# A change to a kernel

A Trainium2 kernel in raw Bass for eight cores. Each change is traced through the code before it is run; then its result is given, and at the end why.

## The inputs

From the reference program:

~~~python
D_MODEL = 4096
BATCH = 1
SEQ = 8192
DEPTH = 1
PLE_DIM = 256
HEAD_DIM = 64
ATTN_WIDTH = D_MODEL // 2
N_Q_HEADS = ATTN_WIDTH // HEAD_DIM
GQA_GROUP = 8
N_KV_HEADS = N_Q_HEADS // GQA_GROUP
KV_WIDTH = N_KV_HEADS * HEAD_DIM
WINDOW = 128
BLOCK = 128
POOL_WINDOWS = (2, 4, 8, 16)
N_POOL_GROUPS = 4
POOL_WIDTH = D_MODEL // 2
POOL_GROUP_DIM = POOL_WIDTH // N_POOL_GROUPS
IN_WIDTH = ATTN_WIDTH + 2 * KV_WIDTH + POOL_WIDTH + 2 * D_MODEL
D_FF = 11008
CONV_WIDTH = 3
RMS_EPS = 1e-6
MASK_VALUE = -1e30
kernel_name = "hybrid_swa_sink_pool_convffn_ple"
def setup_inputs(seed: int = 0) -> dict:
    key = jax.random.key(seed)
    ks = jax.random.split(key, 24)
    f32 = jnp.float32
    def w(k, shape, fan_in):
        return jax.random.normal(k, shape, f32) * (fan_in ** -0.5)
    def gain(k, n):
        return 1.0 + 0.05 * jax.random.normal(k, (DEPTH, n), f32)
    return {
        "x": jax.random.normal(ks[0], (BATCH, SEQ, D_MODEL), f32),
        "p": jax.random.normal(ks[1], (DEPTH, BATCH, SEQ, PLE_DIM), f32),
        "norm_mix_pre": gain(ks[2], D_MODEL),
        "w_in": w(ks[3], (DEPTH, D_MODEL, IN_WIDTH), D_MODEL),
        "attn_sinks": jax.random.normal(ks[4], (DEPTH, N_Q_HEADS), f32),
        "w_pool": w(ks[5], (DEPTH, N_POOL_GROUPS, POOL_GROUP_DIM, POOL_GROUP_DIM), POOL_GROUP_DIM),
        "pool_scale": 1.0 + 0.1 * jax.random.normal(ks[6], (DEPTH, POOL_WIDTH), f32),
        "w_branch_attn": w(ks[7], (DEPTH, ATTN_WIDTH, D_MODEL), ATTN_WIDTH),
        "w_branch_pool": w(ks[8], (DEPTH, POOL_WIDTH, D_MODEL), POOL_WIDTH),
        "w_out": w(ks[9], (DEPTH, D_MODEL, D_MODEL), D_MODEL),
        "norm_mix_post": gain(ks[10], D_MODEL),
        "norm_ffn_pre": gain(ks[11], D_MODEL),
        "w_up": w(ks[12], (DEPTH, D_MODEL, 2 * D_FF), D_MODEL),
        "conv_w": w(ks[13], (DEPTH, CONV_WIDTH, 2 * D_FF), CONV_WIDTH),
        "conv_b": 0.01 * jax.random.normal(ks[14], (DEPTH, 2 * D_FF), f32),
        "w_down": w(ks[15], (DEPTH, D_FF, D_MODEL), D_FF),
        "norm_ffn_post": gain(ks[16], D_MODEL),
        "norm_ple_gate": gain(ks[17], D_MODEL),
        "w_ple_gate": w(ks[18], (DEPTH, D_MODEL, D_MODEL), D_MODEL),
        "w_ple": w(ks[19], (DEPTH, PLE_DIM, D_MODEL), PLE_DIM),
        "norm_ple_post": gain(ks[20], D_MODEL),
    }
~~~

## The kernel

This version passes the check below. Parts that the changes do not touch are left out, as marked.

~~~python
import numpy as np
from contextlib import ExitStack
import concourse.bass as bass
import concourse.mybir as mybir
from concourse.bass_utils import run_bass_kernel_spmd
F32 = mybir.dt.float32
BF16 = mybir.dt.bfloat16
AF = mybir.ActivationFunctionType
ALU = mybir.AluOpType
D = 4096
NCH = 32
DFF = 11008
NFF = 86
TOK = 1024
NE = 1026
NP = 342
HALO = 134
NH = TOK + HALO
NHP = 386
EO = HALO - 2
T0 = EO - 128
NU = 1044
NUP = 348
UO = EO - 18
KW = T0 + 1280
COL_K, COL_V, COL_U, COL_GA, COL_GP = 2048, 2304, 2560, 4608, 8704
EPS = 1e-6
N_CORES = 8
POOL_WINDOWS = (2, 4, 8, 16)
N_BF = 14
RING0 = 184320
ARENA = RING0 + 2048 * N_BF
NRES = 76
NDIR = 33
XP = 256
XROW = XP + TOK
NSTREAM = NFF - NRES
def kf(ks, f):
    return [(k, f) for k in ks]
K32 = list(range(32))
K16 = list(range(16))
def up_order():
    return list(range(NRES, NFF)) + list(range(NDIR)) + list(range(NDIR, NRES))
# ... lines 44 to 60 left out
P1 = [30, 31] + list(range(22, 30)) + list(range(22))
P2 = list(range(28, 32)) + list(range(28))
# ... lines 63 to 78 left out
    dn = [[(k, 2 * g + j) for k in down_order(g) for j in (0, 1)] for g in range(16)]
# ... lines 80 to 85 left out
BLOCKS = {"wdnh": 4, "wpl0": 6, "wpl": 2}
def nblocks(name):
    return BLOCKS.get(name, 8)
def slab_table():
    seq, at, pos = [], {}, {}
    def seg(key, name, n):
        at.setdefault(key, len(seq))
        p0 = pos.get(name, 0)
        pos[name] = p0 + n
        seq.extend((name, p0 + i) for i in range(n))
# ... lines 96 to 115 left out
    for f in range(2, 32):
        seg(("o", f), "wout", 4)
    for j in range(NFF):
        seg(("up", j), "wup", 8)
    for g in range(14):
        seg(("dn", g), "wdn", 21)
        seg(("dnh", g), "wdnh", 1)
    at[("dn", 14)] = at[("dn", 15)] = len(seq)
    for i in range(21):
        seq.extend([("wdn", 14 * 21 + i), ("wdn", 15 * 21 + i)])
    seq.extend([("wdnh", 14), ("wdnh", 15)])
    seg(("pg", 0), "wg", 12)
    seg(("pl", 0), "wpl0", 1)
    for f in range(3, 32):
        seg(("pg", f), "wg", 4)
        seg(("pl", f), "wpl", 1)
    at["end"] = len(seq)
    return seq, at
def GATE_ORDER(f):
    return ("ga", "ya", "gp", "yp") if f > 0 else ("ga", "gp", "yp", "ya")
def bank_table():
    out, n, alt = {}, [0, 0], [0]
    def put(key, p=None):
        if p is None:
            p = alt[0]
            alt[0] ^= 1
        n[p] += 1
        out[key] = (p, n[p])
    def pool(gi):
        for j in range(4):
            put(("pw", 4 * gi + j))
# ... lines 147 to 170 left out
SLABS, AT = slab_table()
GRP = bank_table()
def end_of(key):
    n = {"k": 4, "u": 4, "pw": 2, "q": 4, "ga": 4, "gp": 4, "ya": 2, "yp": 2, "pg": 4, "pl": 1, "dn": 22, "up": 8,
         "o": 4}[key[0]]
    if key in (("o", 0), ("o", 1)):
        return AT[("o", 0)] + 8
    if key == ("pg", 0):
        return AT[key] + 12
    if key[0] == "dn" and key[1] >= 14:
        return AT[key] + 44
    return AT[key] + n
def third_unit(f, t):
    if f < 2:
        return None
    at_ = {2: 0, 4: 1, 7: 2, 10: 3, 12: 4, 15: 5, 18: 6, 20: 7, 23: 8}
    u = at_.get(12 * (f % 2) + t)
    return None if u is None else 9 * (f // 2 - 1) + u
UNITS = 72
def unit(n):
    u = n % 9
    return n // 9, u // 2, (u % 2 if u < 8 else None)
def down_slab(g, pos):
    if g >= 14:
        return AT[("dn", g)] + 2 * (pos // 4) + g - 14
    return AT[("dn", g)] + pos // 4
# ... lines 197 to 214 left out
    def dies(s):
        return down_slab(15, max(order.index(2 * s), order.index(2 * s + 1))) + 1
# ... lines 217 to 233 left out
def h2_homes():
    r = {i: s for w, i, s, f in pass2_loads() if w == "r"}
    return [43, 44] + [r[2 * m] for m in range(2, 16)]
def last_tenants():
    return {s: (w, i) for w, i, s, f in pass2_loads() if s not in h2_homes()}
def urgent():
    return {f[1] for w, i, s, f in pass2_loads() if f[0] == "st"}
def pass3_slots():
    t = last_tenants()
    order = sorted(t, key=lambda s: (t[s][0] == "x", t[s][1]))
    return order[:8], order[8:]
def after_pass():
    t = last_tenants()
    return [t[s][1] for s in pass3_slots()[0] if t[s][0] == "x"]
def pass3_order():
    t = last_tenants()
    stay = {P2[t[s][1]]: s for s in pass3_slots()[1]}
    have_r = list(range(24, 32))
    first = [c for c in have_r if c in stay]
    second = [c for c in stay if c not in have_r]
    third = [c for c in have_r if c not in stay]
    return first + second + third + [c for c in range(24) if c not in stay], stay
# ... lines 256 to 278 left out
    def put(key, b):
        b = b if b < 38 else b - 5
        if b >= 40:
            n.setdefault(b, (nstream + 45 - b) // 6 if b < 46 else 1)
        n[b] = n.get(b, 0) + 1
        out[key] = (b, 16 * n[b])
# ... lines 285 to 302 left out
LAND = landings()
V_BANK = (6, 7, 0, 1, 2)
def build_nc():
    nc = bass.Bass("TRN2", target_bir_lowering=False, dynamic_dma_scratch_size=4096)
    P = plans()
    uo = up_order()
    do = [down_order(g) for g in range(16)]
    def din(name, shape, dt=F32):
        return nc.dram_tensor(name, list(shape), dt, kind="ExternalInput").ap()
    def dscr(name, shape, dt=F32):
        return nc.dram_tensor(name, list(shape), dt, kind="Internal").ap()
# ... lines 314 to 326 left out
    out_d = nc.dram_tensor("out", [NCH, 128, TOK], F32, kind="ExternalOutput").ap()
# ... lines 328 to 335 left out
    with st:
        def sb(name, shape, dt):
            return st.enter_context(nc.sbuf_tensor("sb_" + name, list(shape), dt))
        def sem(name):
            return st.enter_context(nc.semaphore("s_" + name))
        def sems(name, n):
            return [sem(f"{name}{i}") for i in range(n)]
        arena = sb("arena", [128, ARENA // 2], BF16)
        gains = sb("gains", [128, 6, NCH], F32)
# ... lines 345 to 356 left out
        ps = st.enter_context(nc.psum_tensor("ps", [128, 8, 512], F32))
        def av(off, n, dt):
            nb = n * (4 if dt == F32 else 2)
            assert off % 4 == 0 and nb % 4 == 0 and off + nb <= ARENA, (off, nb)
            v = arena[:, off // 2:(off + nb) // 2]
            return v.bitcast(F32) if dt == F32 else v
        def avs(off, count, n, dt):
            nb = n * (4 if dt == F32 else 2)
            return [av(off + i * nb, n, dt) for i in range(count)]
        wbf = avs(RING0, N_BF, 1024, BF16)
        SZ_H0 = NCH * NH * 2
        SZ_E = NE * 2
        SL = NE * 4
        h0 = avs(0, NCH, NH, BF16)
        O_AT = SZ_H0
        at = avs(O_AT, 16, NE, BF16)
        O_PO = O_AT + 16 * SZ_E
        po = avs(O_PO, 16, NE, BF16)
        O_T = O_PO + 16 * SZ_E
        kd = avs(O_T, 4, KW, BF16)
        O_V = O_T + 4 * KW * 2
        vt = avs(O_V, 10, 576, BF16)
        vtall = av(O_V, 5760, BF16)
        O_E = O_V + 10 * 1152
# ... lines 381 to 384 left out
        O_SG = O_E + 6208 + 8192
        SGA = [av(O_T, NE, F32), av(O_V, NE, F32)]
        SGP = [av(O_SG, NE, F32), av(O_V + 4104, NE, F32)]
        MST = avs(O_E, 2, NE, BF16)
# ... lines 389 to 400 left out
        O_S = NCH * SZ_E
# ... lines 402 to 405 left out
        sq1 = avs(O_S + 27 * SL, 2, TOK, BF16)
        h1p = avs(0, NCH, NE, BF16)
# ... lines 408 to 410 left out
        O_AH = NRES * 2048
# ... lines 412 to 421 left out
        h2p = [av(4096 * h2_homes()[i // 2] + 2048 * (i % 2), TOK, BF16) for i in range(NCH)]
        sq2 = avs(41 * 4096, 2, TOK, BF16)
        SG = [slot[38], slot[39]]
# ... lines 425 to 427 left out
        pTt = avs(40 * 4096, 2, TOK, BF16)
# ... lines 429 to 431 left out
        X1 = {i: slot1[s] for part in L1 for w, i, s, f in part if w == "x"}
        RR1 = {i: rs1[P1[i] % 8] for i in range(2, 10)}
        RR1.update({i: (late1[s - 28] if s >= 28 else slot1[s]) for part in L1 for w, i, s, f in part if w == "r"})
        X2 = {i: slot[s] for w, i, s, f in L2 if w == "x"}
# ... lines 436 to 443 left out
        s_p = sems("p_in", 2)
# ... lines 445 to 458 left out
        s_pe = sem("slab_used")
# ... lines 460 to 467 left out
        s_sqrt = sem("sqrt_act")
# ... lines 469 to 478 left out
        s_h = sem("h_act")
        s_gelu = sem("gelu_act")
        s_const = sem("const_dve")
        s_h0 = sem("h0_dve")
        s_rstd = sem("rstd_dve")
        s_kd = sem("kd_dve")
        s_hacc = sem("head_acc_dve")
        s_rstdT = sem("rstd_tokens_dve")
        s_mx = sem("mx_dve")
        s_msk = sem("mask_dve")
        s_at = sem("at_dve")
        s_qf = sem("third_read")
        s_mgd = sem("merged_dve")
        s_x = sem("x_dve")
        s_lx = sem("x1_dve")
        s_conv_done = sem("conv_dve")
        s_prod = sem("prod_dve")
        s_r3 = sem("r3_dve")
        s_chain = sem("chain_dve")
        s_acc = sem("acc_dve")
        s_free = sems("set_read", 2)
        s_pair = sems("pair_read", 4)
        def s3(ap):
            return ap.rearrange("p (h n) -> p h n", h=3)
        def s2(ap):
            return ap.rearrange("p (h n) -> p h n", h=2)
        def set_done(e, key):
            p, n = GRP[key]
            e.wait_ge(s_free[p], n)
        def bank3(key):
            return 3 * GRP[key][0]
        def psum3(key, w=NP):
            return ps[:, bank3(key):bank3(key) + 3, 0:w]
        PAIR, npair = {}, [0, 0, 0, 0]
        def put_pair(key, q):
            npair[q] += 1
            PAIR[key] = (q, npair[q])
# ... lines 516 to 526 left out
        def psum2(key):
            q = PAIR[key][0]
            return ps[:, 2 * q:2 * q + 2, :]
        def pair_done(e, key):
            q, n = PAIR[key]
            e.wait_ge(s_pair[q], n)
        stream = [(g, k) for g in range(15) for k in do[g] if k >= NRES]
        def landed(e, key):
            b, n = LAND[key]
            e.wait_ge(s_in[b], n)
# ... lines 537 to 539 left out
        XST = {key: (n % 10, 16 * (n // 10 + 1)) for n, key in enumerate(xorder)}
        LST = {c: (c % 4, 16 * (c // 4 + 1 + (c % 4 < 2))) for c in range(30)}
        R3ST = {f: (f % 8, 16 * (f // 8 + 1 + (4 if f % 8 < 6 else 3))) for f in range(24)}
        def x_stored(e, p, i):
            b, n = XST[(p, i)]
            e.wait_ge(s_xst[b], n)
# ... lines 546 to 548 left out
        def stored_a(e, i):
            q, n = a_stored[i]
            e.wait_ge(s_ao[q], n)
        def up_index(i):
            return uo.index(i)
        def tensor(t):
            def slab(s):
                t.wait_ge(s_w[s % N_BF], 16 * (s // N_BF + 1))
                return wbf[s % N_BF]
            def take(key):
                p, n = GRP[key]
                if n > 1:
                    t.wait_ge(s_free[p], n - 1)
                return 3 * p
            def take_pair(key):
                q, n = PAIR[key]
                if n > 1:
                    t.wait_ge(s_pair[q], n - 1)
                return 2 * q
            def chunk(s0, ns, b0, npc, pw, rhs, before=None):
                for i in range(ns):
                    w = slab(s0 + i)
                    nb = nblocks(SLABS[s0 + i][0])
                    for q in range(nb):
                        k = 8 * i + q
                        if before is not None:
                            before(k)
                        for h in range(npc):
                            mm = t.matmul(out=ps[:, b0 + h, 0:pw], lhsT=w[:, q * 128:(q + 1) * 128], rhs=rhs(k, h),
                                          start=(k == 0), stop=(k == 8 * ns - 9 + nb))
                    mm.then_inc(s_pe, 1)
                    yield i
            def run(steps):
                for _ in steps:
                    pass
# ... lines 584 to 595 left out
                def kq(kt, h, dst, q0, w):
                    return t.matmul(out=dst, lhsT=kd[j][64 * h:64 * h + 64, T0 + 128 * kt:T0 + 128 * kt + 128],
                                    rhs=atall[64 * h:64 * h + 64, 2 * p:2 * p + 2, q0:q0 + w], start=True, stop=True)
# ... lines 599 to 614 left out
                def v1(kt, h):
                    o = 128 * j + (0 if h else 64)
                    return vt[kt][:, o:o + 128]
# ... lines 618 to 635 left out
            def attention(n):
                if n is None:
                    return
                if n >= 2:
                    values(n - 2)
                if n < UNITS and unit(n)[2] != 1:
                    scores(n)
# ... lines 643 to 710 left out
            for f in range(16):
                if f == 0:
                    t.wait_ge(s_sqrt, 1)
                if f == 1:
                    t.wait_ge(s_kd, 4)
# ... lines 716 to 720 left out
            def rhs_e(k, h):
                return h0[k][:, EO + h * NP:EO + (h + 1) * NP]
# ... lines 723 to 776 left out
                          skip_group_check=True)
            mm.then_inc(s_penorm, 1)
            bu = [bank3(("up", 0, 0)), bank3(("up", 0, 1))]
            take(("up", 0, 0))
            take(("up", 0, 1))
            t.wait_ge(s_sqrt, 2)
            for i in range(8):
                w = slab(AT[("up", 0)] + i)
                for q in range(8):
                    n, j = 4 * i + q // 2, q % 2
                    if j == 0:
                        t.wait_ge(s_halo, 1 if n < 16 else 3)
                        t.wait_ge(s_h, 2 * n + 1)
                    if n == 0:
                        t.wait_ge(s_x, j + 1)
                    for h in range(3):
                        mm = t.matmul(out=ps[:, bu[j] + h, 0:NP], lhsT=w[:, q * 128:(q + 1) * 128],
                                      rhs=h1p[n][:, h * NP:(h + 1) * NP], start=(n == 0), stop=(n == 31))
                    if q == 7:
                        mm.then_inc(s_pe, 1)
                    if j == 1:
                        t.wait_ge(s_h, 2 * n + 2)
                        for h in range(2):
                            mm = t.matmul(out=ps[:, 6 + h, :], lhsT=ones_b[:], rhs=sq1[n % 2][:, h * 512:(h + 1) * 512],
                                          start=(n == 0), stop=(n == 31))
# ... lines 802 to 858 left out
            pair_done(t, ("d", 28))
            for h in range(2):
                mm = t.matmul(out=ps[:, h, :], lhsT=ones_f[:], rhs=acce[:, h * 512:(h + 1) * 512], start=True, stop=True)
            mm.then_inc(s_penorm, 1)
            t.wait_ge(s_sqrt, 4)
            for f in range(3):
                take_pair(("g", f))
            for i in range(12):
                w = slab(AT[("pg", 0)] + i)
                for q in range(8):
                    n, f = (8 * i + q) // 3, (8 * i + q) % 3
                    if f == 0:
                        t.wait_ge(s_h, 64 + 2 * n + 1)
                    if n == 0 and f > 0:
                        t.wait_ge(s_x, 33 + f)
                    for h in range(2):
                        mm = t.matmul(out=ps[:, 2 * f + h, :], lhsT=w[:, q * 128:(q + 1) * 128],
                                      rhs=h2p[n][:, h * 512:(h + 1) * 512], start=(n == 0), stop=(n == 31))
                    if q == 7:
                        mm.then_inc(s_pe, 1)
                    if f == 2:
                        if n == 0:
                            t.wait_ge(s_x, 36)
                        t.wait_ge(s_h, 64 + 2 * n + 2)
                        for h in range(2):
                            mm = t.matmul(out=ps[:, 6 + h, :], lhsT=ones_b[:], rhs=sq2[n % 2][:, h * 512:(h + 1) * 512],
                                          start=(n == 0), stop=(n == 31))
                        mm.then_inc(s_pesq, 1)
            t.wait_ge(s_sqrt, 5)
            for q in range(2):
                t.wait_ge(s_p[q], 16)
            w = slab(AT[("pl", 0)])
            for f in range(3):
                b0 = take_pair(("p", f))
                for k in range(2):
                    q = 2 * f + k
                    for h in range(2):
                        mm = t.matmul(out=ps[:, b0 + h, :], lhsT=w[:, q * 128:(q + 1) * 128],
                                      rhs=pTt[k][:, h * 512:(h + 1) * 512], start=(k == 0), stop=(k == 1))
                mm.then_inc(s_pe if f == 2 else s_pepl, 1)
            for f in range(3, 32):
                b0 = take_pair(("g", f))
                run(chunk(AT[("pg", f)], 4, b0, 2, 512, lambda k, h: h2p[k][:, h * 512:(h + 1) * 512]))
                b0 = take_pair(("p", f))
                run(chunk(AT[("pl", f)], 1, b0, 2, 512, lambda k, h: pTt[k][:, h * 512:(h + 1) * 512]))
            t.wait_ge(s_acc, 93)
            pair_done(t, ("p", 31))
            pair_done(t, ("g", 31))
            pair_done(t, ("p", 30))
            pair_done(t, ("g", 30))
            for h in range(2):
                mm = t.matmul(out=ps[:, h, :], lhsT=ones_f[:], rhs=accf[:, h * 512:(h + 1) * 512], start=True, stop=True)
            mm.then_inc(s_penorm, 1)
        def scalar(a):
            def sqrt(dst, src):
                return a.activation(out=dst, in_=src, func=AF.Sqrt, bias=epst[:])
            for c in range(NCH):
                landed(a, ("xh", c))
                if c >= 3:
                    a.wait_ge(s_hacc, c - 2)
                a.activation(out=sqh[c % 2] if c else acch, in_=xh[c % 9], func=AF.Square).then_inc(s_sq, 1)
            a.wait_ge(s_pe, 4)
            a.activation(out=s3(kraw), in_=ps[:, 3:6, 0:NHP], func=AF.Copy).then_inc(s_raw, 1)
            a.wait_ge(s_pev, 1)
            for n in (2, 3, 4, 0, 1):
# ... lines 924 to 929 left out
            a.wait_ge(s_hsum, 1)
            sqrt(s3(rstd_b[:, 0:NH]), ps[:, 0:3, 0:NHP]).then_inc(s_sqrt, 1)
            a.wait_ge(s_hsum, 2)
            sqrt(rstdT[:, 0:9], ps[:, 6, 0:9])
            a.activation(out=rstdT[0:2, 9:10], in_=ps[0:2, 6, 9:10], func=AF.Sqrt, bias=epst[0:2, :]).then_inc(s_sqrtT, 1)
            a.wait_ge(s_sink, 16)
            a.activation(out=esink[:], in_=esink[:], func=AF.Exp).then_inc(s_esink, 1)
            a.wait_ge(s_rstdT, 1)
            a.wait_ge(s_raw, 6)
            for i in range(10):
# ... lines 940 to 942 left out
                a.activation(out=vt[i][0:m, 0:512].rearrange("p (j n) -> p j n", j=4)[:, :, 64:128],
                             in_=vraw[i // 2][0:m, 256 * (i % 2):256 * (i % 2) + 256].rearrange("p (j n) -> p j n", j=4),
                             func=AF.Copy, scale=rstdT[0:m, i:i + 1]).then_inc(s_v, 1)
            def pool_maps(gi, js=range(4)):
                for j in js:
                    f = 4 * gi + j
                    if j % 2 == 0:
                        a.wait_ge(s_pepw, 2 * gi + j // 2 + 1)
                    else:
                        a.wait_ge(s_pe, (AT[("pw", 3, j // 2)] if gi == 3 else AT[("pw", gi)] + j // 2) + 1)
                    if f == 0:
                        a.wait_ge(s_small, 32)
                    p = GRP[("pw", f)][0]
                    a.activation(out=s3(po[f]), in_=psum3(("pw", f)), func=AF.Copy,
                                 scale=pscale[:, f:f + 1]).then_inc(s_free[p], 1)
            for f in range(16):
                if f % 4 == 1 and f > 4:
                    pool_maps(f // 4 - 1)
            def weights(n):
                p, tt, s = unit(n)
                b0 = (3, 5)[n % 2]
                a.wait_ge(s_pes, n + 1)
                if n >= 3:
                    a.wait_ge(s_pepv, n - 2)
                if tt < 4:
                    a.activation(out=s2(Et[n % 3]), in_=ps[:, b0:b0 + 2, :], func=AF.Exp, scale=0.125).then_inc(s_exp, 1)
                else:
                    a.activation(out=s2(Ex), in_=ps[:, b0:b0 + 2, 0:8], func=AF.Exp, scale=0.125).then_inc(s_exp, 1)
            def out_of_bank(n):
                p, tt, s = unit(n)
# ... lines 973 to 987 left out
            def attention(n):
                if n is None:
                    return
                if n >= 2:
                    out_of_bank(n - 2)
                if n < UNITS:
                    weights(n)
# ... lines 995 to 1002 left out
            def gate(s, f):
# ... lines 1004 to 1009 left out
                if s[0] == "g":
# ... lines 1011 to 1014 left out
                    dst = (SGA if s == "ga" else SGP)[f % 2]
                    a.activation(out=dst, in_=dst, func=AF.Sigmoid).then_inc(s_sig, 1)
                if s == "ga" and 1 <= f <= 30:
                    a.wait_ge(s_mgd, f)
# ... lines 1019 to 1024 left out
            def halo1(f):
                i = POS1[f]
                return a.activation(out=Rh[:, 2 * i:2 * i + 2], in_=ps[:, bank3(("o", f)), 0:2], func=AF.Copy,
                                    scale=gains[:, 1, f:f + 1])
            for f in range(32):
                a.wait_ge(s_pe, end_of(("o", f)))
                src = psum3(("o", f))
                if f < 30:
                    if f >= 8:
                        a.wait_ge(s_rst[f % 8], 16 * (f // 8))
                    a.activation(out=s3(rs1[f % 8]), in_=src, func=AF.Copy).then_inc(s_rcopy, 1)
                    halo1(f)
                if f >= 2:
# ... lines 1038 to 1040 left out
                    sq.then_inc(s_free[GRP[("o", f)][0]], 1)
                    a.wait_ge(s_rcopy, f + 1)
                    a.dma_start(out=R1_d[f], in_=rs1[f % 8][:, 2:NE]).then_inc(s_rst[f % 8], 16)
                else:
                    sq.then_inc(s_lastsq, 1)
                    halo1(f).then_inc(s_rcopy, 1)
            a.wait_ge(s_penorm, 1)
            sqrt(s2(rpost[:, 2:NE]), ps[:, 6:8, :])
            sqrt(rpost[:, 0:2], ps[:, bank3(("o", 30)), 400:402]).then_inc(s_sqrt, 1)
            for i in range(NCH):
                c = P1[i]
                a.wait_ge(s_x, i + 1)
                a.activation(out=h1p[i][:, 2:NE], in_=X1[i][:, 2:NE], func=AF.Copy,
                             scale=gains[:, 2, c:c + 1]).then_inc(s_h, 1)
                if i >= 2:
                    a.wait_ge(s_pesq, i - 1)
                a.activation(out=sq1[i % 2], in_=X1[i][:, 2:NE], func=AF.Square).then_inc(s_h, 1)
                if i < 2:
                    a.dma_start(out=x1_d[c], in_=X1[i][:, 2:NE]).then_inc(s_lst[i], 16)
            a.wait_ge(s_pesq, 32)
            sqrt(s2(rstd_b[:, 2:NE]), ps[:, 6:8, :])
            sqrt(rstd_b[:, 0:2], ps[:, bank3(("up", 0, 0)), 400:402]).then_inc(s_sqrt, 1)
            nst = [0]
            def store_a(j):
                i = uo[j]
                if not NDIR <= i < NRES:
                    a.wait_ge(s_prod, j + 1)
                    q = nst[0] % 2
                    nst[0] += 1
                    a.dma_start(out=a_d[i], in_=aout[q]).then_inc(s_ao[q], 16)
            def store_x1(c):
                a.wait_ge(s_lx, c + 1)
                a.dma_start(out=x1_d[c], in_=slot1[c % 4][:, 2:NE]).then_inc(s_lst[c % 4], 16)
            def gelu(j):
                a.wait_ge(s_conv_done, 2 * j + 1)
                if j >= 2:
                    a.wait_ge(s_prod, j - 1)
                a.activation(out=gact[j % 2], in_=cv[0], func=AF.Gelu_apprx_tanh).then_inc(s_gelu, 1)
            for j in range(NFF):
                gelu(j)
# ... lines 1081 to 1086 left out
                a.wait_ge(s_ao[q], 16 * ((NFF - NRES + NDIR + 1 - q) // 2))
            for f in range(28):
                a.wait_ge(s_pe, end_of(("dn", f // 2)))
                src = psum2(("d", f))
                if f >= 2:
                    a.wait_ge(s_rst2[f % 2], 16 * (f // 2))
                a.activation(out=s2(r2s[f % 2]), in_=src, func=AF.Copy).then_inc(s_rcopy, 1)
                if f >= 2:
                    a.wait_ge(s_acc, 31 + f - 1)
                a.activation(out=s2(sqe if f else acce), in_=src, func=AF.Square).then_inc(s_pair[PAIR[("d", f)][0]], 1)
                a.wait_ge(s_rcopy, 32 + f + 1)
                a.dma_start(out=R2_d[f], in_=r2s[f % 2]).then_inc(s_rst2[f % 2], 16)
            a.wait_ge(s_pe, end_of(("dn", 14)))
            a.wait_ge(s_acc, 31 + 27)
            for f in range(28, 32):
                a.activation(out=s2(sqlast[f - 28]), in_=psum2(("d", f)), func=AF.Square).then_inc(s_lastsq, 1)
            for q in range(2):
                a.wait_ge(s_rst2[q], 16 * 14)
            a.activation(out=s2(r2s[0]), in_=psum2(("d", 28)), func=AF.Copy).then_inc(s_pair[PAIR[("d", 28)][0]], 1)
            a.wait_ge(s_penorm, 2)
            sqrt(s2(rstd_b[:, 0:TOK]), ps[:, 0:2, :]).then_inc(s_sqrt, 1)
            def store_x(p, i, dst, src):
                b, n = XST[(p, i)]
                if n > 16:
                    a.wait_ge(s_xst[b], n - 16)
                a.dma_start(out=dst, in_=src).then_inc(s_xst[b], 16)
            for i in range(NCH):
                c = P2[i]
                a.wait_ge(s_x, 32 + i + 1)
                a.activation(out=h2p[i], in_=X2[i], func=AF.Copy, scale=gains[:, 4, c:c + 1]).then_inc(s_h, 1)
                if i >= 2:
                    a.wait_ge(s_pesq, 32 + i - 1)
                a.activation(out=sq2[i % 2], in_=X2[i], func=AF.Square).then_inc(s_h, 1)
                if i in urgent():
                    store_x(2, i, x2_d[c], X2[i])
            a.wait_ge(s_pesq, 64)
            sqrt(s2(rstd_b[:, 0:TOK]), ps[:, 6:8, :]).then_inc(s_sqrt, 1)
            for i in after_pass():
                store_x(2, i, x2_d[P2[i]], X2[i])
            def sigmoid(f):
                pair_done(a, ("g", f))
                a.activation(out=SG[f % 2], in_=SG[f % 2], func=AF.Sigmoid).then_inc(s_sig, 1)
            def square3(f):
                pair_done(a, ("p", f))
                if f >= 2:
                    a.wait_ge(s_acc, 62 + f - 1)
                a.activation(out=sqf if f else accf, in_=r3s[f % 8], func=AF.Square).then_inc(s_rsq, 1)
                if f < 24:
                    a.dma_start(out=R3_d[f], in_=r3s[f % 8]).then_inc(s_rst[f % 8], 16)
# ... lines 1136 to 1142 left out
            a.wait_ge(s_penorm, 3)
            sqrt(s2(rstd_b[:, 0:TOK]), ps[:, 0:2, :]).then_inc(s_sqrt, 1)
            for i in range(NCH):
                a.wait_ge(s_x, 64 + i + 1)
                store_x(3, i, out_d[P3[i]], X3[i])
            for b in range(10):
                a.wait_ge(s_xst[b], max(n for (bb, n) in XST.values() if bb == b))
        def vector(v):
            nchain = [0]
            def link(ins):
                nchain[0] += 1
                ins.then_inc(s_chain, 1)
                v.wait_ge(s_chain, nchain[0])
            def accumulate(acc, sq, n):
                v.tensor_tensor(out=acc, in0=acc, in1=sq, op=ALU.add).then_inc(s_acc, 1)
                v.wait_ge(s_acc, n)
            def recip(w):
                return v.reciprocal(out=rstd_b[:, 0:w], in_=rstd_b[:, 0:w])
# ... lines 1161 to 1164 left out
            for c in range(NCH):
                landed(v, ("xh", c))
                v.tensor_scalar(out=h0[c], in0=xh[c % 9], scalar1=gains[:, 0, c:c + 1], scalar2=None,
                                op0=ALU.mult).then_inc(s_h0, 1)
                if c:
                    v.wait_ge(s_sq, c + 1)
                    v.tensor_tensor(out=acch, in0=acch, in1=sqh[c % 2], op=ALU.add).then_inc(s_hacc, 1)
                    v.wait_ge(s_hacc, c)
            v.wait_ge(s_sqrt, 1)
            recip(NH).then_inc(s_rstd, 1)
            v.wait_ge(s_sqrtT, 1)
# ... lines 1176 to 1178 left out
            def kd_half(j, src):
                p0 = 64 * (j % 2)
                v.memset(ap=kd[j][:, NH:KW], constant=0.0)
                v.tensor_tensor(out=s3(kd[j][p0:p0 + 64, 0:NH]), in0=src[p0:p0 + 64], in1=s3(rstd_b[p0:p0 + 64, 0:NH]),
                                op=ALU.mult).then_inc(s_kd, 1)
            v.wait_ge(s_raw, 1)
            kd_half(0, s3(kraw))
# ... lines 1186 to 1190 left out
            for f in range(16):
                gi = f // 4
                v.wait_ge(s_pe, end_of(("u", f)))
                v.tensor_tensor(out=s3(ut), in0=psum3(("u", f), NUP), in1=s3(rstd_b[:, UO:UO + NU]),
                                op=ALU.mult).then_inc(s_free[GRP[("u", f)][0]], 1)
                set_done(v, ("u", f))
                cur, width, i = ut, 1, 0
# ... lines 1198 to 1213 left out
            def masked(n):
                p, tt, s = unit(n)
                v.wait_ge(s_exp, n + 1)
                if tt < 4:
                    e, mk = Et[n % 3], mask[:, 1 if tt == 0 else 0, :]
                else:
                    e, mk = Ex, maskt[:]
                v.tensor_tensor(out=e, in0=e, in1=mk, op=ALU.mult).then_inc(s_msk, 1)
            def divided(n):
                p, tt, s = unit(n)
                if s == 0:
                    return
                g, w = 5 * p + tt, (256 if tt < 4 else 2)
                r, x = rt[g % 2][:, 0:2 * w], nt[g % 2][:, 0:2 * w]
                v.wait_ge(s_den, n + 1)
                link(v.reciprocal(out=r, in_=r))
                v.tensor_tensor(out=atall[:, 2 * p:2 * p + 2, 256 * tt:256 * tt + w], in0=s2(x), in1=s2(r),
                                op=ALU.mult).then_inc(s_at, 1)
            def attention(n):
                if n is None:
                    return
                if n >= 2:
                    divided(n - 2)
                if n < UNITS:
                    masked(n)
            def third(f, h, last, dst):
                if h < 2:
                    v.wait_ge(s_third, 2 * f + h + 1)
                else:
                    v.wait_ge(s_pe, last)
                v.tensor_tensor(out=dst[:, h * NP:(h + 1) * NP], in0=ps[:, (3 * f + h) % 2, 0:NP],
                                in1=rstd_b[:, EO + h * NP:EO + (h + 1) * NP], op=ALU.mult).then_inc(s_qf, 1)
            v.wait_ge(s_mask, 48)
            for f in range(16):
# ... lines 1248 to 1253 left out
            def gate(s, f):
# ... lines 1255 to 1266 left out
                if (s, f) == ("yp", 0):
                    attention(UNITS)
                    attention(UNITS + 1)
                v.wait_ge(s_pe, end_of((s, f)))
                p = GRP[(s, f)][0]
                if s[0] == "g":
                    v.tensor_tensor(out=s3(dst), in0=psum3((s, f)), in1=s3(rstd_b[:, EO:EO + NE]),
                                    op=ALU.mult).then_inc(s_free[p], 1)
                    return
                v.wait_ge(s_sig, sig_n[("ga" if s == "ya" else "gp", f)])
                v.tensor_tensor(out=s3(dst), in0=s3(dst), in1=psum3((s, f)), op=ALU.mult).then_inc(s_free[p], 1)
                if s == ("yp" if f else "ya"):
                    set_done(v, ("ya", f))
# ... lines 1280 to 1292 left out
            for f in range(1, 32):
# ... lines 1294 to 1299 left out
                accumulate(accs, sqc, f)
            v.wait_ge(s_sqrt, 2)
            v.reciprocal(out=rpost, in_=rpost).then_inc(s_rstd, 1)
            v.wait_ge(s_rstd, 2)
            def residual(c, X, R, gi, rstd):
                link(v.scalar_tensor_tensor(out=R, in0=R, scalar=gains[:, gi, c:c + 1], in1=rstd, op0=ALU.mult,
                                            op1=ALU.mult))
                return v.tensor_tensor(out=X, in0=X, in1=R, op=ALU.add)
            for i in range(NCH):
                c = P1[i]
                landed(v, ("x1", i))
                if i < 2:
                    residual(c, s3(X1[i]), psum3(("o", c)), 1, s3(rpost)).then_inc(s_x, 1)
                    continue
                if i >= 10:
                    landed(v, ("r1", i))
                else:
                    v.wait_ge(s_rst[c % 8], 16 * (c // 8 + 1))
                residual(c, X1[i][:, 2:NE], RR1[i][:, 2:NE], 1, rpost[:, 2:NE]).then_inc(s_x, 1)
            v.wait_ge(s_sqrt, 3)
            recip(NE).then_inc(s_rstd, 1)
            v.wait_ge(s_rstd, 3)
            def conv(j, val):
                i = uo[j]
                f = NFF + i if val else i
                u, d = ug[val], cv[val]
                v.wait_ge(s_pe, end_of(("up", j)) - (0 if val or j == 0 else 4))
                p = GRP[("up", j, val)][0]
                if j >= 1:
                    v.wait_ge(s_conv_done, 2 * j - 1 + val)
                v.tensor_tensor(out=s3(u), in0=psum3(("up", j, val)), in1=s3(rstd_b[:, 0:NE]),
                                op=ALU.mult).then_inc(s_free[p], 1)
                set_done(v, ("up", j, val))
                if not val and j >= 1:
# ... lines 1334 to 1340 left out
                if val:
# ... lines 1342 to 1345 left out
                    else:
# ... lines 1347 to 1349 left out
                        dst = aout[n % 2]
                    v.tensor_tensor(out=dst, in0=d, in1=gact[j % 2], op=ALU.mult).then_inc(s_prod, 1)
                    v.wait_ge(s_prod, j + 1)
            out_no = {i: n for n, i in enumerate(x for x in uo if not NDIR <= x < NRES)}
            def again(c):
                landed(v, ("lx", c))
                landed(v, ("lr", c))
                residual(c, slot1[c % 4][:, 2:NE], slot1[4 + c % 4][:, 2:NE], 1, rpost[:, 2:NE]).then_inc(s_lx, 1)
# ... lines 1358 to 1366 left out
            for f in range(1, 32):
# ... lines 1368 to 1373 left out
                accumulate(acce, sqe if f < 28 else sqlast[f - 28], 31 + f)
            v.wait_ge(s_sqrt, 4)
            recip(TOK).then_inc(s_rstd, 1)
            v.wait_ge(s_rstd, 4)
            for i in range(NCH):
                c = P2[i]
                landed(v, ("x2", i))
                if 1 <= i < 4:
                    residual(c, s2(X2[i]), psum2(("d", c)), 3, s2(rstd_b[:, 0:TOK])).then_inc(s_x, 1)
                    continue
                if i >= 4:
                    landed(v, ("r2", i))
                residual(c, X2[i], RR2[i], 3, rstd_b[:, 0:TOK]).then_inc(s_x, 1)
            v.wait_ge(s_sqrt, 5)
            recip(TOK).then_inc(s_rstd, 1)
            v.wait_ge(s_rstd, 5)
            def ple_gate(f):
                v.wait_ge(s_pe, end_of(("pg", f)) if f >= 3 else AT[("pg", 0)] + 12)
                if f >= 2:
                    pair_done(v, ("p", f - 2))
                v.tensor_tensor(out=s2(SG[f % 2]), in0=psum2(("g", f)), in1=s2(rstd_b[:, 0:TOK]),
                                op=ALU.mult).then_inc(s_pair[PAIR[("g", f)][0]], 1)
            def ple_prod(f):
                if f < 2:
                    v.wait_ge(s_pepl, f + 1)
                else:
                    v.wait_ge(s_pe, AT[("pl", max(f, 3))] + 1 if f >= 3 else AT[("pl", 0)] + 1)
                v.wait_ge(s_sig, 64 + f + 1)
                if f >= 8:
# ... lines 1403 to 1408 left out
                v.tensor_tensor(out=s2(r3s[f % 8]), in0=s2(SG[f % 2]), in1=psum2(("p", f)),
                                op=ALU.mult).then_inc(s_pair[PAIR[("p", f)][0]], 1)
            def ple_square(f):
                v.wait_ge(s_rsq, f + 1)
                accumulate(accf, sqf, 62 + f)
# ... lines 1414 to 1424 left out
            ple_square(31)
            v.wait_ge(s_sqrt, 6)
            recip(TOK).then_inc(s_rstd, 1)
            v.wait_ge(s_rstd, 6)
            for i in range(NCH):
                if P3[i] not in STAY:
                    landed(v, ("x3", i))
                if P3[i] < 24:
                    landed(v, ("r3", i))
                residual(P3[i], X3[i], RR3[i], 5, rstd_b[:, 0:TOK]).then_inc(s_x, 1)
        def gpsimd(g):
            def fetch(s):
                name, idx = SLABS[s]
                if s >= N_BF:
                    g.wait_ge(s_pe, s - N_BF + 1)
                g.dma_start(out=wbf[s % N_BF][:, 0:128 * nblocks(name)], in_=wd[name][idx]).then_inc(s_w[s % N_BF], 16)
# ... lines 1441 to 1453 left out
            def link(ins):
                nh[0] += 1
                ins.then_inc(s_hchain, 1)
                g.wait_ge(s_hchain, nh[0])
# ... lines 1458 to 1466 left out
            g.tensor_tensor(out=h1all[:, 0:16, 0:2], in0=xc2[:, 0:16, :],
                            in1=gpos[:, 0:16].unsqueeze(2).broadcast_to([128, 16, 2]), op=ALU.mult).then_inc(s_halo, 1)
            link(g.tensor_tensor(out=Rh[:], in0=xc, in1=xc, op=ALU.mult))
            for n in (32, 16, 8, 4):
                link(g.tensor_tensor(out=Rh[:, 0:n], in0=Rh[:, 0:n], in1=Rh[:, n:2 * n], op=ALU.add))
            g.tensor_tensor(out=Rh[:, 0:2], in0=Rh[:, 0:2], in1=Rh[:, 2:4], op=ALU.add).then_inc(s_halo, 1)
            g.wait_ge(s_halo, 2)
            g.wait_ge(s_x, 18)
            g.tensor_tensor(out=h1all[:, 16:32, 0:2], in0=xc2[:, 16:32, :],
                            in1=gpos[:, 16:32].unsqueeze(2).broadcast_to([128, 16, 2]), op=ALU.mult).then_inc(s_halo, 1)
            for s in range(AT[("up", 0)] + N_BF, AT[("pg", 0)] + 4):
                fetch(s)
            g.wait_ge(s_pe, AT[("pg", 0)])
            g.wait_ge(s_acc, 62)
            for q in range(2):
                g.dma_start(out=pTt[q], in_=pT_in[q]).then_inc(s_p[q], 16)
            for s in range(AT[("pg", 0)] + 4, len(SLABS)):
                fetch(s)
        def sync(y):
            def load_x(c):
                if c >= 9:
                    y.wait_ge(s_sq, c - 8)
                    y.wait_ge(s_h0, c - 8)
                y.dma_start(out=xh[c % 9], in_=xT[c][:, XP - HALO:XROW]).then_inc(s_in[LAND[("xh", c)][0]], 16)
# ... lines 1491 to 1501 left out
            def dup(j):
                p0 = 64 * (j % 2)
                y.wait_ge(s_kd, j + 1)
                y.dma_start(out=kd[j][64 - p0:128 - p0, 0:NH], in_=kd[j][p0:p0 + 64, 0:NH]).then_inc(s_kdup[j], 16)
# ... lines 1506 to 1514 left out
            def put(key, dst, src):
                y.dma_start(out=dst, in_=src).then_inc(s_in[LAND[key][0]], 16)
# ... lines 1517 to 1545 left out
            def streamed(n):
                g, k = stream[n]
                return down_slab(15 if g == 14 else g, do[g].index(k)) + 1
            def load_stream():
                n = ringpos[0]
                if n >= len(stream):
                    return
                g, k = stream[n]
                ringpos[0] += 1
                if g == 0:
                    stored_a(y, k)
                if n >= 6:
                    y.wait_ge(s_pe, streamed(n - 6))
                y.dma_start(out=ring[n % 6], in_=a_d[k]).then_inc(s_ring[n % 6], 16)
# ... lines 1560 to 1609 left out
        s_pepl = sem("ple_summed")
# ... lines 1611 to 1617 left out
def _pack(w, seq, nb=8):
    kk, n = w.shape
    wb = w.reshape(kk // 128, 128, n // 128, 128)
    ks = np.array([k for k, _ in seq])
    fs = np.array([f for _, f in seq])
    out = np.empty((len(seq) // nb, 128, nb, 128), np.float32)
    for s in range(len(seq) // nb):
        out[s] = wb[ks[s * nb:s * nb + nb], :, fs[s * nb:s * nb + nb], :].transpose(1, 0, 2)
    return out.reshape(len(seq) // nb, 128, nb * 128)
# ... lines 1627 to 1639 left out
def make_in_maps(inp, cores=range(N_CORES)):
    f = lambda a: np.ascontiguousarray(np.asarray(a, dtype=np.float32))
    P = plans()
# ... lines 1643 to 1646 left out
    gains = np.ascontiguousarray(gl.reshape(6, NCH, 128).transpose(2, 0, 1)).reshape(128, 6 * NCH)
# ... lines 1648 to 1665 left out
        wpl0=_pack(f(inp["w_ple"])[0], P["wpl0"], 6), wpl=_pack(f(inp["w_ple"])[0], P["wpl"], 2),
        gains=gains, convp=convp, pscale=pscale, sinks=sinks, mask=mask, maskt=mt)
# ... lines 1668 to 1684 left out
_NC_CACHE = {}
def kernel(**inputs):
    if "nc" not in _NC_CACHE:
        _NC_CACHE["nc"] = build_nc()
    nc = _NC_CACHE["nc"]
    in_maps = make_in_maps(inputs)
    res = run_bass_kernel_spmd(nc, in_maps, core_ids=list(range(N_CORES)))
    out = np.concatenate([np.asarray(r["out"], dtype=np.float32).reshape(D, TOK).T for r in res.results], axis=0)
    return np.ascontiguousarray(out).reshape(1, N_CORES * TOK, D)
~~~

## The check

Each version is built for the chip and then run in the instruction-level simulator with its race detector on. The run must end, and the outputs must be finite and agree with the reference within bounds. A version can fail by a data race, a semaphore race, a deadlock, NaN or inf, wrong values, a read of memory that it has not written, or a refusal by the build. The simulator fills memory that was never written with NaN and refuses most reads of bytes that still belong to an earlier tile.

## Change 1, to the kernel above

~~~diff
--- before.py
+++ after.py
@@ -125,9 +125,10 @@
         seq.extend([("wdn", 14 * 21 + i), ("wdn", 15 * 21 + i)])
     seq.extend([("wdnh", 14), ("wdnh", 15)])
     seg(("pg", 0), "wg", 12)
-    seg(("pl", 0), "wpl0", 1)
     for f in range(3, 32):
         seg(("pg", f), "wg", 4)
+        if f == 3:
+            seg(("pl", 0), "wpl0", 1)
         seg(("pl", f), "wpl", 1)
     at["end"] = len(seq)
     return seq, at
@@ -491,6 +492,7 @@
         s_mgd = sem("merged_dve")
         s_x = sem("x_dve")
         s_lx = sem("x1_dve")
+        s_hl = sem("last_h_dve")
         s_conv_done = sem("conv_dve")
         s_prod = sem("prod_dve")
         s_r3 = sem("r3_dve")
@@ -786,7 +788,10 @@
                     n, j = 4 * i + q // 2, q % 2
                     if j == 0:
                         t.wait_ge(s_halo, 1 if n < 16 else 3)
-                        t.wait_ge(s_h, 2 * n + 1)
+                        if n < 31:
+                            t.wait_ge(s_h, 2 * n + 1)
+                        else:
+                            t.wait_ge(s_hl, 1)
                     if n == 0:
                         t.wait_ge(s_x, j + 1)
                     for h in range(3):
@@ -868,7 +873,10 @@
                 for q in range(8):
                     n, f = (8 * i + q) // 3, (8 * i + q) % 3
                     if f == 0:
-                        t.wait_ge(s_h, 64 + 2 * n + 1)
+                        if n < 31:
+                            t.wait_ge(s_h, 64 + 2 * n + 1)
+                        else:
+                            t.wait_ge(s_hl, 2)
                     if n == 0 and f > 0:
                         t.wait_ge(s_x, 33 + f)
                     for h in range(2):
@@ -884,21 +892,22 @@
                             mm = t.matmul(out=ps[:, 6 + h, :], lhsT=ones_b[:], rhs=sq2[n % 2][:, h * 512:(h + 1) * 512],
                                           start=(n == 0), stop=(n == 31))
                         mm.then_inc(s_pesq, 1)
-            t.wait_ge(s_sqrt, 5)
-            for q in range(2):
-                t.wait_ge(s_p[q], 16)
-            w = slab(AT[("pl", 0)])
-            for f in range(3):
-                b0 = take_pair(("p", f))
-                for k in range(2):
-                    q = 2 * f + k
-                    for h in range(2):
-                        mm = t.matmul(out=ps[:, b0 + h, :], lhsT=w[:, q * 128:(q + 1) * 128],
-                                      rhs=pTt[k][:, h * 512:(h + 1) * 512], start=(k == 0), stop=(k == 1))
-                mm.then_inc(s_pe if f == 2 else s_pepl, 1)
             for f in range(3, 32):
                 b0 = take_pair(("g", f))
                 run(chunk(AT[("pg", f)], 4, b0, 2, 512, lambda k, h: h2p[k][:, h * 512:(h + 1) * 512]))
+                if f == 3:
+                    t.wait_ge(s_sqrt, 5)
+                    for q in range(2):
+                        t.wait_ge(s_p[q], 16)
+                    w = slab(AT[("pl", 0)])
+                    for e in range(3):
+                        b0 = take_pair(("p", e))
+                        for k in range(2):
+                            q = 2 * e + k
+                            for h in range(2):
+                                mm = t.matmul(out=ps[:, b0 + h, :], lhsT=w[:, q * 128:(q + 1) * 128],
+                                              rhs=pTt[k][:, h * 512:(h + 1) * 512], start=(k == 0), stop=(k == 1))
+                        mm.then_inc(s_pe if e == 2 else s_pepl, 1)
                 b0 = take_pair(("p", f))
                 run(chunk(AT[("pl", f)], 1, b0, 2, 512, lambda k, h: pTt[k][:, h * 512:(h + 1) * 512]))
             t.wait_ge(s_acc, 93)
@@ -1050,11 +1059,12 @@
             for i in range(NCH):
                 c = P1[i]
                 a.wait_ge(s_x, i + 1)
-                a.activation(out=h1p[i][:, 2:NE], in_=X1[i][:, 2:NE], func=AF.Copy,
-                             scale=gains[:, 2, c:c + 1]).then_inc(s_h, 1)
+                if i < 31:
+                    a.activation(out=h1p[i][:, 2:NE], in_=X1[i][:, 2:NE], func=AF.Copy,
+                                 scale=gains[:, 2, c:c + 1]).then_inc(s_h, 1)
                 if i >= 2:
                     a.wait_ge(s_pesq, i - 1)
-                a.activation(out=sq1[i % 2], in_=X1[i][:, 2:NE], func=AF.Square).then_inc(s_h, 1)
+                a.activation(out=sq1[i % 2], in_=X1[i][:, 2:NE], func=AF.Square).then_inc(s_h, 1 if i < 31 else 2)
                 if i < 2:
                     a.dma_start(out=x1_d[c], in_=X1[i][:, 2:NE]).then_inc(s_lst[i], 16)
             a.wait_ge(s_pesq, 32)
@@ -1096,9 +1106,10 @@
                 a.activation(out=s2(sqe if f else acce), in_=src, func=AF.Square).then_inc(s_pair[PAIR[("d", f)][0]], 1)
                 a.wait_ge(s_rcopy, 32 + f + 1)
                 a.dma_start(out=R2_d[f], in_=r2s[f % 2]).then_inc(s_rst2[f % 2], 16)
-            a.wait_ge(s_pe, end_of(("dn", 14)))
             a.wait_ge(s_acc, 31 + 27)
             for f in range(28, 32):
+                if f % 2 == 0:
+                    a.wait_ge(s_pe, end_of(("dn", 14)) - (f == 28))
                 a.activation(out=s2(sqlast[f - 28]), in_=psum2(("d", f)), func=AF.Square).then_inc(s_lastsq, 1)
             for q in range(2):
                 a.wait_ge(s_rst2[q], 16 * 14)
@@ -1113,10 +1124,11 @@
             for i in range(NCH):
                 c = P2[i]
                 a.wait_ge(s_x, 32 + i + 1)
-                a.activation(out=h2p[i], in_=X2[i], func=AF.Copy, scale=gains[:, 4, c:c + 1]).then_inc(s_h, 1)
+                if i < 31:
+                    a.activation(out=h2p[i], in_=X2[i], func=AF.Copy, scale=gains[:, 4, c:c + 1]).then_inc(s_h, 1)
                 if i >= 2:
                     a.wait_ge(s_pesq, 32 + i - 1)
-                a.activation(out=sq2[i % 2], in_=X2[i], func=AF.Square).then_inc(s_h, 1)
+                a.activation(out=sq2[i % 2], in_=X2[i], func=AF.Square).then_inc(s_h, 1 if i < 31 else 2)
                 if i in urgent():
                     store_x(2, i, x2_d[c], X2[i])
             a.wait_ge(s_pesq, 64)
@@ -1316,6 +1328,9 @@
                 else:
                     v.wait_ge(s_rst[c % 8], 16 * (c // 8 + 1))
                 residual(c, X1[i][:, 2:NE], RR1[i][:, 2:NE], 1, rpost[:, 2:NE]).then_inc(s_x, 1)
+            v.wait_ge(s_x, 32)
+            v.tensor_scalar(out=h1p[31][:, 2:NE], in0=X1[31][:, 2:NE], scalar1=gains[:, 2, P1[31]:P1[31] + 1], scalar2=None,
+                            op0=ALU.mult).then_inc(s_hl, 1)
             v.wait_ge(s_sqrt, 3)
             recip(NE).then_inc(s_rstd, 1)
             v.wait_ge(s_rstd, 3)
@@ -1384,6 +1399,9 @@
                 if i >= 4:
                     landed(v, ("r2", i))
                 residual(c, X2[i], RR2[i], 3, rstd_b[:, 0:TOK]).then_inc(s_x, 1)
+            v.wait_ge(s_x, 64)
+            v.tensor_scalar(out=h2p[31], in0=X2[31], scalar1=gains[:, 4, P2[31]:P2[31] + 1], scalar2=None,
+                            op0=ALU.mult).then_inc(s_hl, 1)
             v.wait_ge(s_sqrt, 5)
             recip(TOK).then_inc(s_rstd, 1)
             v.wait_ge(s_rstd, 5)
~~~

### Trace

1. Hunks in order.
- `slab_table`: the one-slab `wpl0` segment moves from after the 12 `pg 0` slabs to after the four `pg 3` slabs.
- New semaphore `s_hl`.
- TensorE, up pass: the n=31 wait becomes `s_hl>=1`. PLE pass: the n=31 wait becomes `s_hl>=2`.
- TensorE: the `p0..p2` block, with its `s_sqrt>=5` and `s_p` waits, moves behind the `g3` chunk.
- ScalarE: the i=31 copies into `h1p`/`h2p` are dropped and the i=31 Square increments `s_h` by 2. The squares of `d28`, `d29` wait one slab less.
- VectorE: two new `tensor_scalar` ops write `h1p[31]` and `h2p[31]`.

2. Slab order. Let A = `AT[("pg",0)]`. Previously pg0 was A..A+11, pl0 A+12, pg3 A+13..16, pl3 A+17. Now pg3 is A+12..15, pl0 A+16, pl3 A+17, and pg4 starts at A+18 as before. TensorE consumes 12, then 4 through `chunk(AT[("pg", f)], 4, ...)`, then `slab(AT[("pl", 0)])`, then pl3. That is ring order. Each slab gives one `s_pe`: pl0's comes from `s_pe if e == 2`. VectorE's waits use `end_of(("pg",3))` = A+16, `AT[("pl",0)]+1` = A+17 and, for f=3, `AT[("pl",3)]+1` = A+18, all recomputed from the table. `_pack` indexes per name, and each name's own order is unchanged. `fetch` uses the same table and needs only `s_pe >= s-13`. Counts agree.

3. pT loads. GpSimd issues them after `fetch` up to A+3, on `s_pe>=A` and `s_acc>=62`, and before fetching A+4. TensorE's wait on `s_p` still precedes the first `pTt` read, including pl3's. `nc.gpsimd` does not need pl0 consumed to get there. Closed.

4. Does `g3` now stand in front of something it needs? `take_pair(("g",3))` waits for the preceding tenant of its pair. g0, g1, g2 hold pairs 0, 1, 2 (`2 * f + h`); the sums of squares hold banks 6 and 7.
- Pair 2: g2 is released by `ple_gate(2)`, which first does `pair_done(v, ("p", f - 2))`, that is p0. p0's matmuls are now behind g3, so that would be a cycle.
- Pair 0 or 1 directly after g0 or g1: `ple_gate(0)` and `ple_gate(1)` need only `s_pe>=A+12` and `s_rstd>=5`, so g3 proceeds.
- Pair 3: the `s_sqrt>=5` wait now comes too late to protect the sqrt's read of banks 6 and 7.

The assignment lies in lines left out between `put_pair` and `psum2`. The final waits on p31, g31, p30, g30 suggest four pairs alternating by parity. Such a scheme fits g3=2, p3=3, but also p0=3, p1=1, p2=3, g3=0, p3=1, g4=2. In the second, pair 0's tenants are g0, g3 and pair 3's p0, p2, so moving the block changes no count. The printed lines do not decide between them; this remains the main risk.

5. The second case run by hand. VectorE does gate 0 and releases pair 0; TensorE runs g3 into banks 0 and 1. The wait for gate 0 implies `s_rstd` 5, hence `s_sqrt` 5. Then p0 goes to banks 6 and 7 after the explicit `s_sqrt` wait, `s_pepl` 1 frees `ple_prod(0)`, gate 2 follows, and `s_pepl` 2 frees product 1. No loop appears, provided that VectorE's left-out loop does not put gate 3 ahead of product 1; gate 3 itself waits for p1's release, so it cannot have.

6. `s_h` totals. Pass 1: i=0..30 give 62, then the last Square gives 2, total 64. The wait for `2*31+2` = 64 is met only by that Square. The pass-2 total is 128, matching `64+64`. The value 63 is never a separate step, and the printed n=31 wait for it has been replaced. Count closed.

7. `s_hl`. VectorE increments to 1 after `h1p[31]` and to 2 after `h2p[31]`. Only TensorE's printed waits use it, in that order. No cycle: VectorE needs `s_x>=32`, produced by its own earlier residuals, which do not depend on TensorE's n=31 matmuls. The `s_x` wait is also the needed read-after-write fence; the Trainium skill states that VectorE's drain alone does not make a same-engine read safe.

8. Are the new operands legal and ordered? fp32 SBUF in, bf16 SBUF out, and a [128,1] fp32 scalar column of `gains`. `h1p[31][:, 2:NE]` is disjoint from GpSimd's columns 0:2. The older tenants' reads by TensorE precede `s_penorm` and so `s_sqrt` 2, which VectorE has waited on. `h2p[31]` is the second half of the slot that held R of i=30; that residual finished before `s_x` 64, and ScalarE's `h2p[30]` is the first half. ScalarE's Square reads X concurrently, read against read.

9. Could a later DMA overwrite X1[31] while VectorE still reads it? A loader waiting only on `s_h>=64` would no longer cover that read. The waits of the `lx`/`lr` loads sit in left-out parts of `sync`, so this stays open. Later printed VectorE writers of those bytes come behind `v.wait_ge(s_rstd, 3)`, whose increment is made by the `recip` after the read. For X2[31], later VectorE use comes behind `v.wait_ge(s_rstd, 5)`, whose increment is made by the `recip` after the read.

10. Early squares. With B = `AT[("dn",14)]`, the order ends wdnh14 (B+42), wdnh15 (B+43). `end - 1` = B+43 is reached once wdnh14's matmuls complete, so d28 and d29 are final: 21·8+4 = 172 = 86·2 blocks. The skill states matmuls complete in program order. `d28..d31` appear in banks 0..7 by pair (the first g matmuls wait for the residuals of 29 and 30 in turn), so ScalarE reads banks 0–3 while TensorE writes 4–7: no bank shared. What does `sqlast[0..1]` overlay? TensorE may still be reading the last two tiles for g=15. The definition of `sqlast` is left out, so an overlap cannot be shown or excluded.

11. For f=30, `f % 2 == 0` restores the full wait, and f=31 follows it. The `s_acc>=58` wait stays before all four. `r2s[0]` copying d28 follows on the same engine, and the `s_penorm` matmul still needs `pair_done` of d28.

12. Weighing. Slab order, `s_h`, `s_hl` and the bank split all close on printed lines. What stays open is g3's pair (a certain deadlock if it is pair 2), then `sqlast`'s overlay and the loaders' waits. The moved block leaves the pair table untouched, which fits an assignment where g3 follows g0 directly. The riskiest access is g3's first matmul, closed only by `take_pair`'s wait on `ple_gate`. The forecast leans towards a pass, with deadlock at that wait as the leading alternative.

Verdict before the run: it passes the check (chance of passing: 60 in 100).

### Result

The version passed the check.

## Why change 1 passed

A near version failed with a semaphore race:

~~~text
SemaphoreRace: DVE (I-48011) increments semaphore 226:s_h_act from 62 to 63 and is not ordered after PE (I-18116)'s wait for it >= 39, which can be met by Activation (I-45355) (incremented it to 39) and also by this update: on hardware the wait may pass after either.
~~~

From that version to this one:

~~~diff
--- before.py
+++ after.py
@@ -493,4 +493,5 @@
         s_x = sem("x_dve")
         s_lx = sem("x1_dve")
+        s_hl = sem("last_h_dve")
         s_conv_done = sem("conv_dve")
         s_prod = sem("prod_dve")
@@ -788,5 +789,8 @@
                     if j == 0:
                         t.wait_ge(s_halo, 1 if n < 16 else 3)
-                        t.wait_ge(s_h, 2 * n + 1 + (n == 31))
+                        if n < 31:
+                            t.wait_ge(s_h, 2 * n + 1)
+                        else:
+                            t.wait_ge(s_hl, 1)
                     if n == 0:
                         t.wait_ge(s_x, j + 1)
@@ -870,5 +874,8 @@
                     n, f = (8 * i + q) // 3, (8 * i + q) % 3
                     if f == 0:
-                        t.wait_ge(s_h, 64 + 2 * n + 1 + (n == 31))
+                        if n < 31:
+                            t.wait_ge(s_h, 64 + 2 * n + 1)
+                        else:
+                            t.wait_ge(s_hl, 2)
                     if n == 0 and f > 0:
                         t.wait_ge(s_x, 33 + f)
@@ -1058,5 +1065,5 @@
                 if i >= 2:
                     a.wait_ge(s_pesq, i - 1)
-                a.activation(out=sq1[i % 2], in_=X1[i][:, 2:NE], func=AF.Square).then_inc(s_h, 1)
+                a.activation(out=sq1[i % 2], in_=X1[i][:, 2:NE], func=AF.Square).then_inc(s_h, 1 if i < 31 else 2)
                 if i < 2:
                     a.dma_start(out=x1_d[c], in_=X1[i][:, 2:NE]).then_inc(s_lst[i], 16)
@@ -1122,5 +1129,5 @@
                 if i >= 2:
                     a.wait_ge(s_pesq, 32 + i - 1)
-                a.activation(out=sq2[i % 2], in_=X2[i], func=AF.Square).then_inc(s_h, 1)
+                a.activation(out=sq2[i % 2], in_=X2[i], func=AF.Square).then_inc(s_h, 1 if i < 31 else 2)
                 if i in urgent():
                     store_x(2, i, x2_d[c], X2[i])
@@ -1324,5 +1331,5 @@
             v.wait_ge(s_x, 32)
             v.tensor_scalar(out=h1p[31][:, 2:NE], in0=X1[31][:, 2:NE], scalar1=gains[:, 2, P1[31]:P1[31] + 1], scalar2=None,
-                            op0=ALU.mult).then_inc(s_h, 1)
+                            op0=ALU.mult).then_inc(s_hl, 1)
             v.wait_ge(s_sqrt, 3)
             recip(NE).then_inc(s_rstd, 1)
@@ -1395,5 +1402,5 @@
             v.wait_ge(s_x, 64)
             v.tensor_scalar(out=h2p[31], in0=X2[31], scalar1=gains[:, 4, P2[31]:P2[31] + 1], scalar2=None,
-                            op0=ALU.mult).then_inc(s_h, 1)
+                            op0=ALU.mult).then_inc(s_hl, 1)
             v.wait_ge(s_sqrt, 5)
             recip(TOK).then_inc(s_rstd, 1)
~~~

The riskiest place is handing the last `h` chunk of each pass to VectorE, since TensorE's waits on `s_h` assume that ScalarE alone raises it, in order. The near version let VectorE raise `s_h` too. The message names its increment from 62 to 63 as not ordered after PE's wait for `>= 39`, which ScalarE's increment meets and which this one could also meet.

39 is 2·19+1, the wait for `h1p[19]`; VectorE's `v.wait_ge(s_x, 32)` follows from its own residuals, not from this wait of TensorE. An increment that could stand in for the one awaited must be ordered after that wait or after the increments that the wait counted.

The lines that keep this version right are `.then_inc(s_hl, 1)` on both new `tensor_scalar` ops and TensorE's `t.wait_ge(s_hl, 1)` and `t.wait_ge(s_hl, 2)`. ScalarE is again the only printed writer of `s_h`, and `1 if i < 31 else 2` keeps the totals at 64 and 128. The second `s_hl` increment is ordered after the first wait: it follows `s_x` 64, hence `s_sqrt` 4, which stands behind TensorE's later matmuls. In the moved `pl0` block, slab table and TensorE order agree.

The trace in hindsight. The forecast was right. Steps 6 and 7 decided it: `s_h` stays with ScalarE, and `s_hl` has one writer and two ordered waits. They closed counts and deadlock, but did not spell out the race that VectorE as a second writer of `s_h` would bring.

Step 10's count holds: BLOCKS gives `wdnh` 4, so 21·8+4 = 172 is the 86·2 blocks of `dn 14`, which is what d28 and d29 need.

Step 4 left g3's pair open, resting on left-out lines and a guessed alternation; the pass excludes the deadlock that pair 2 would bring. Steps 9 and 10 left the `lx`/`lr` loaders' waits and `sqlast`'s overlay open; the simulator reported no race on either, which settles nothing about the chip.

To carry over. When one of a series of increments moves to another engine, check whether the old semaphore's earlier waits could be met by the new engine's increment; if nothing orders it after them or after the increments that they counted, give it a semaphore of its own and restore the old total.
